# First-step weight splits moved from GpSimd to ScalarE and VectorE, and start-up loads reordered in the heads and conv phases

A Trainium2 kernel in raw Bass, reviewed for correctness before it was run.

## The reference

~~~python
import jax, jax.numpy as jnp
from jax import lax
import numpy as np
D_MODEL = 1024
BATCH = 1
SEQ = 1024
DEPTH = 1
DEC_BATCH = 8
DEC_SEQ = 8
PAST_LEN = 8192
PAGE_SIZE = 128
CONV_DIM = D_MODEL // 2
CONV_W = 3
GLA_HEADS = 4
GLA_DK = D_MODEL // 2
GLA_DV = D_MODEL
GLA_HEAD_K = GLA_DK // GLA_HEADS
GLA_HEAD_V = GLA_DV // GLA_HEADS
GLA_GATE_RANK = 16
GLA_GATE_TAU = 16.0
GLA_CHUNK = 16
PEER_HEADS = 8
PEER_NKEYS = 128
PEER_EXPERTS = PEER_NKEYS * PEER_NKEYS
PEER_QDIM = 256
PEER_HALF = PEER_QDIM // 2
PEER_TOPK = 16
PEER_BLOCK = 128
N_MOD = 6
EPS = 1e-6
IN_SIZES = (CONV_DIM, CONV_DIM, CONV_DIM, GLA_DK, GLA_DK, GLA_DV, GLA_DV, D_MODEL, D_MODEL, GLA_GATE_RANK)
W_IN_COLS = sum(IN_SIZES)
kernel_name = "hybrid_conv_gla_peer_decoder_step"
def rms_norm(x, w):
    x32 = x.astype(jnp.float32)
    y = x32 * lax.rsqrt(jnp.mean(x32 * x32, axis=-1, keepdims=True) + EPS)
    return (y * w.astype(jnp.float32)).astype(x.dtype)
def short_conv(u, buf, w, bias):
    t = u.shape[1]
    full = jnp.concatenate([buf.astype(u.dtype), u], axis=1)
    y = bias + w[CONV_W - 1] * full[:, CONV_W - 1:CONV_W - 1 + t]
    for i in range(CONV_W - 1):
        y = y + w[i] * full[:, i:i + t]
    return y, full[:, t:].astype(buf.dtype)
def gla_chunked(q, k, v, log_a, s0):
    b, t, h, _ = q.shape
    dv = v.shape[-1]
    n_chunks = -(-t // GLA_CHUNK)
    pad = n_chunks * GLA_CHUNK - t
    def prep(a):
        a = jnp.pad(a.astype(jnp.float32), ((0, 0), (0, pad), (0, 0), (0, 0)))
        return a.reshape(b, n_chunks, GLA_CHUNK, h, a.shape[-1]).transpose(1, 0, 3, 2, 4)
    qc, kc, vc, gc = prep(q), prep(k), prep(v), prep(log_a)
    causal = jnp.tril(jnp.ones((GLA_CHUNK, GLA_CHUNK), dtype=bool))[None, None, :, :, None]
    def step(s, inp):
        qi, ki, vi, gi = inp
        cum = jnp.cumsum(gi, axis=2)
        o_inter = jnp.einsum('bhcd,bhde->bhce', qi * jnp.exp(cum), s)
        rel = cum[:, :, :, None, :] - cum[:, :, None, :, :]
        decay = jnp.exp(jnp.where(causal, rel, -jnp.inf))
        scores = jnp.einsum('bhid,bhjd,bhijd->bhij', qi, ki, decay)
        o = o_inter + jnp.einsum('bhij,bhje->bhie', scores, vi)
        last = cum[:, :, -1:, :]
        s_new = jnp.exp(last[:, :, 0, :])[..., None] * s + jnp.einsum('bhjd,bhje->bhde', ki * jnp.exp(last - cum), vi)
        return s_new, o
    s_fin, o = lax.scan(step, s0.astype(jnp.float32), (qc, kc, vc, gc))
    o = o.transpose(1, 0, 3, 2, 4).reshape(b, n_chunks * GLA_CHUNK, h, dv)[:, :t]
    return o, s_fin
def mixer(h, conv_buf, gla_state, w_in, conv_w, conv_b, w_alpha, b_alpha, gla_norm_w, w_proj_a, w_proj_b, w_out):
    bsz, t, _ = h.shape
    points = [int(p) for p in np.cumsum(IN_SIZES)[:-1]]
    bg, cg, hin, q, k, v, r, ga, gb, alow = jnp.split(h @ w_in, points, axis=-1)
    y_conv, new_buf = short_conv(cg * hin, conv_buf, conv_w, conv_b)
    branch_a = (bg * y_conv) @ w_proj_a
    log_a = jax.nn.log_sigmoid((alow @ w_alpha + b_alpha).astype(jnp.float32)) / GLA_GATE_TAU
    qh = q.reshape(bsz, t, GLA_HEADS, GLA_HEAD_K) * (GLA_HEAD_K ** -0.5)
    kh = k.reshape(bsz, t, GLA_HEADS, GLA_HEAD_K)
    vh = v.reshape(bsz, t, GLA_HEADS, GLA_HEAD_V)
    ah = log_a.reshape(bsz, t, GLA_HEADS, GLA_HEAD_K)
    o, s_new = gla_chunked(qh, kh, vh, ah, gla_state)
    o = rms_norm(o.astype(h.dtype), gla_norm_w.reshape(GLA_HEADS, GLA_HEAD_V))
    o = o.reshape(bsz, t, GLA_DV) * jax.nn.silu(r)
    branch_b = o @ w_proj_b
    merged = jax.nn.sigmoid(ga) * branch_a + jax.nn.sigmoid(gb) * branch_b
    return merged @ w_out, new_buf, s_new.astype(gla_state.dtype)
def peer(h, wq, subkeys, u_tab, v_tab):
    b, t, d = h.shape
    n = b * t
    nb = -(-n // PEER_BLOCK)
    tokens = jnp.pad(h.reshape(n, d), ((0, nb * PEER_BLOCK - n), (0, 0))).reshape(nb, PEER_BLOCK, d)
    def block(xb):
        q = (xb @ wq).reshape(PEER_BLOCK, PEER_HEADS, 2, PEER_HALF)
        s = jnp.einsum('thpd,hpkd->thpk', q, subkeys)
        sv, si = lax.top_k(s, PEER_TOPK)
        cand = (sv[:, :, 0, :, None] + sv[:, :, 1, None, :]).reshape(PEER_BLOCK, PEER_HEADS, PEER_TOPK * PEER_TOPK)
        cand_id = (si[:, :, 0, :, None] * PEER_NKEYS + si[:, :, 1, None, :]).reshape(PEER_BLOCK, PEER_HEADS, PEER_TOPK * PEER_TOPK)
        top_v, top_i = lax.top_k(cand, PEER_TOPK)
        expert = jnp.take_along_axis(cand_id, top_i, axis=-1)
        gate = jax.nn.softmax(top_v.astype(jnp.float32), axis=-1).astype(xb.dtype)
        act = jax.nn.gelu(jnp.einsum('thkd,td->thk', u_tab[expert], xb))
        return jnp.einsum('thk,thkd->td', gate * act, v_tab[expert])
    out = lax.map(block, tokens)
    return out.reshape(nb * PEER_BLOCK, d)[:n].reshape(b, t, d)
def decoder_layer(x, c, conv_buf, gla_state, params):
    (n_mix_pre, n_mix_post, n_ffn_pre, n_ffn_post, w_ada, b_ada, w_in, conv_w, conv_b,
     w_alpha, b_alpha, gla_norm_w, w_proj_a, w_proj_b, w_out, peer_wq, peer_subkeys, peer_u, peer_v) = params
    mod = (jax.nn.silu(c) @ w_ada + b_ada)[:, None, :]
    sh1, sc1, g1, sh2, sc2, g2 = jnp.split(mod, N_MOD, axis=-1)
    h = rms_norm(x, n_mix_pre) * (1.0 + sc1) + sh1
    m, new_buf, new_state = mixer(h, conv_buf, gla_state, w_in, conv_w, conv_b, w_alpha, b_alpha,
                                  gla_norm_w, w_proj_a, w_proj_b, w_out)
    x = x + g1 * rms_norm(m, n_mix_post)
    h = rms_norm(x, n_ffn_pre) * (1.0 + sc2) + sh2
    x = x + g2 * rms_norm(peer(h, peer_wq, peer_subkeys, peer_u, peer_v), n_ffn_post)
    return x, new_buf, new_state
def setup_inputs(seed: int = 0) -> dict:
    key = jax.random.key(seed)
    ks = jax.random.split(key, 26)
    def nrm(k, shape, scale):
        return jax.random.normal(k, shape, jnp.float32) * scale
    def gain(k, width):
        return 1.0 + nrm(k, (DEPTH, width), 0.05)
    return {
        'x_prompt': nrm(ks[0], (BATCH, SEQ, D_MODEL), 1.0),
        'x_sample': nrm(ks[1], (DEC_BATCH, DEC_SEQ, D_MODEL), 1.0),
        'c_prompt': nrm(ks[2], (BATCH, D_MODEL), 1.0),
        'c_sample': nrm(ks[3], (DEC_BATCH, D_MODEL), 1.0),
        'state_conv': nrm(ks[4], (DEPTH, DEC_BATCH, CONV_W - 1, CONV_DIM), 1.0),
        'state_gla': nrm(ks[5], (DEPTH, DEC_BATCH, GLA_HEADS, GLA_HEAD_K, GLA_HEAD_V), 1.0),
        'norm_mix_pre': gain(ks[6], D_MODEL),
        'norm_mix_post': gain(ks[7], D_MODEL),
        'norm_ffn_pre': gain(ks[8], D_MODEL),
        'norm_ffn_post': gain(ks[9], D_MODEL),
        'w_ada': nrm(ks[10], (DEPTH, D_MODEL, N_MOD * D_MODEL), 0.5 * D_MODEL ** -0.5),
        'b_ada': nrm(ks[11], (DEPTH, N_MOD * D_MODEL), 0.02),
        'w_in': nrm(ks[12], (DEPTH, D_MODEL, W_IN_COLS), D_MODEL ** -0.5),
        'conv_w': nrm(ks[13], (DEPTH, CONV_W, CONV_DIM), CONV_W ** -0.5),
        'conv_b': nrm(ks[14], (DEPTH, CONV_DIM), 0.02),
        'w_alpha': nrm(ks[15], (DEPTH, GLA_GATE_RANK, GLA_DK), GLA_GATE_RANK ** -0.5),
        'b_alpha': nrm(ks[16], (DEPTH, GLA_DK), 0.1),
        'gla_norm_w': gain(ks[17], GLA_DV),
        'w_proj_a': nrm(ks[18], (DEPTH, CONV_DIM, D_MODEL), CONV_DIM ** -0.5),
        'w_proj_b': nrm(ks[19], (DEPTH, GLA_DV, D_MODEL), GLA_DV ** -0.5),
        'w_out': nrm(ks[20], (DEPTH, D_MODEL, D_MODEL), D_MODEL ** -0.5),
        'peer_wq': nrm(ks[21], (DEPTH, D_MODEL, PEER_HEADS * PEER_QDIM), D_MODEL ** -0.5),
        'peer_subkeys': nrm(ks[22], (DEPTH, PEER_HEADS, 2, PEER_NKEYS, PEER_HALF), PEER_HALF ** -0.5),
        'peer_u': nrm(ks[23], (DEPTH, PEER_EXPERTS, D_MODEL), D_MODEL ** -0.5),
        'peer_v': nrm(ks[24], (DEPTH, PEER_EXPERTS, D_MODEL), PEER_HEADS ** -0.5),
    }
def reference(x_prompt, x_sample, c_prompt, c_sample, state_conv, state_gla,
              norm_mix_pre, norm_mix_post, norm_ffn_pre, norm_ffn_post, w_ada, b_ada,
              w_in, conv_w, conv_b, w_alpha, b_alpha, gla_norm_w, w_proj_a, w_proj_b, w_out,
              peer_wq, peer_subkeys, peer_u, peer_v):
    yp, ys = x_prompt, x_sample
    conv_p, gla_p, conv_s, gla_s = [], [], [], []
    n_prompt = x_prompt.shape[0]
    for l in range(DEPTH):
        params = (norm_mix_pre[l], norm_mix_post[l], norm_ffn_pre[l], norm_ffn_post[l], w_ada[l], b_ada[l],
                  w_in[l], conv_w[l], conv_b[l], w_alpha[l], b_alpha[l], gla_norm_w[l],
                  w_proj_a[l], w_proj_b[l], w_out[l], peer_wq[l], peer_subkeys[l], peer_u[l], peer_v[l])
        buf0 = jnp.zeros((n_prompt, CONV_W - 1, CONV_DIM), state_conv.dtype)
        s0 = jnp.zeros((n_prompt, GLA_HEADS, GLA_HEAD_K, GLA_HEAD_V), state_gla.dtype)
        yp, bp, sp = decoder_layer(yp, c_prompt, buf0, s0, params)
        ys, bs, ss = decoder_layer(ys, c_sample, state_conv[l], state_gla[l], params)
        conv_p.append(bp)
        gla_p.append(sp)
        conv_s.append(bs)
        gla_s.append(ss)
    return (yp, ys, jnp.stack(conv_p), jnp.stack(gla_p), jnp.stack(conv_s), jnp.stack(gla_s))
_drawn_inputs = setup_inputs
def setup_inputs(seed=0):
    import zlib
    import numpy as np
    out = dict(_drawn_inputs(seed))
    spreads = {}
    factors = {'norm_ffn_post': 3.907, 'conv_b': 2.772}
    for name, (base, spread) in spreads.items():
        noise = np.random.default_rng([zlib.crc32(name.encode()), seed]).standard_normal(out[name].shape)
        drawn = base * np.exp(spread * noise) if base else spread * noise
        out[name] = __import__('jax').numpy.asarray(drawn.astype(out[name].dtype))
    for name, factor in factors.items():
        out[name] = (out[name] * factor).astype(out[name].dtype)
    return out
~~~

## The kernel before

This version passed the check below.

Parts that the change does not touch are left out, as marked.

~~~python
import numpy as np
import concourse.bass as bass
from concourse import mybir
from concourse.alu_op_type import AluOpType as ALU
from contextlib import ExitStack
F32 = mybir.dt.float32
F32R = mybir.dt.float32r
BF16 = mybir.dt.bfloat16
U32 = mybir.dt.uint32
ACT = mybir.ActivationFunctionType
AX = mybir.AxisListType
P = 128
D = 1024
KD = D // P
SEQ = 1024
NSEQ, LSEQ = 8, 8
T = SEQ + NSEQ * LSEQ
NC = 1 + NSEQ
NT = -(-T // P)
TAIL = T - (NT - 1) * P
NST = NT - 1 + NSEQ
TB = [(0, 384), (384, 384), (768, 320)]
CC = D // 2 // P
CW = 3
H, DK, DV = 4, 128, 256
RANK = 16
TAU = 16.0
LV = 7
PH, NK, TOPK = 8, 128, 16
HK = PH * TOPK
GB = 64
NGB = T // GB
CP = 4
NSTEP = NK // CP
PICK_CHUNKS = 3
GATE_CHUNKS = 6
EPS = 1e-6
LOWEST = -3.0e38
# ... lines 39 to 69 left out
class Scope:
# ... lines 71 to 80 left out
    def sb(self, name, shape, dt=F32):
        return self.tensors.enter_context(self.nc.sbuf_tensor(f"{self.name}_{name}", shape, dt))
    def ps(self, name, shape):
        return self.tensors.enter_context(self.nc.psum_tensor(f"{self.name}_{name}", shape, F32))
    def sem(self, name):
        self.sems.append(self.nc.alloc_semaphore(f"{self.name}_{name}"))
# ... lines 87 to 144 left out
def condition_phase(nc, A, G):
    with Scope(nc, "cond") as sc:
        WN = 512
        NL = 6 * D // WN
        NBUF = 3
# ... lines 150 to 165 left out
        PS = G["PS"]
        block = sc.block()
        NF = WN // P
# ... lines 169 to 255 left out
def heads_phase(nc, A, G):
    with Scope(nc, "gla") as sc:
        NW = 6
        NSLOT = 4
        SLOT = (0, 1, 2, 3, 0, 1)
# ... lines 261 to 274 left out
        E = sc.sb("E", [P, 2, LV + 2, P])
# ... lines 276 to 281 left out
        S = sc.sb("S", [P, DV])
        Ss = sc.sb("Ss", [P, NSEQ, DV])
        odd = Ss[:].rearrange("p s e -> p (s e)").rearrange("p (n l i) -> p n l i", n=2, i=P)
        Q2 = (sc.sb("Q", [P, LV, P]), odd[:, 0, 0:LV])
        K2 = (sc.sb("K", [P, LV + 1, P]), odd[:, 1, 0:LV + 1])
        sums, pairs = sc.sb("sums", [P, LV + 2, P], F32R), sc.sb("pairs", [P, LV + 1, P])
        sums_s, pairs_s = sc.sb("sums_s", [TAIL, LV + 2, TAIL], F32R), sc.sb("pairs_s", [TAIL, LV + 1, TAIL])
        SUMS, PAIRS = (sums, sums_s), (pairs, pairs_s)
        prod = soft[:, 0:LV + 1, :]
        kTs = E[0:TAIL, 1, 0:NSEQ, :]
        sg = v[:].rearrange("p t e -> p (t e)")[:, 0:2 * T].rearrange("p (e t) -> p e t", e=2)
        flat = soft[:].rearrange("p t d -> p (t d)")[:, 0:T]
        names = ("small_in low_ready low_mm q_mm k_mm q_out k_out z_mm z_min z_abs g_ready v_mm v_out r_mm r_out r_sig "
                 "e_mm e_exp qk s_mm s_red t_mm t_out o_mm o_out st_mm st_out kts st_in st_saved st_free "
                 "sq_ready sums own act_own scaled normed o_free ob_saved high low_part passed lw_high lw_low "
                 "logged rooted masked masks_set g_high").split()
        M = {n: sc.sem(n) for n in names}
        w_in = [sc.sem(f"w_in{b}") for b in range(2)]
        block = sc.block()
        bank = lambda b: PS[:, b]
        tiles = [(t, rows(t), 0 if t < NT - 1 else 1) for t in range(NT)]
        assert NT % 2
        @block.sync
        def _(sp):
            sp.sem_inc(M["st_free"], 1)
            sp.sem_inc(M["o_free"], 1)
            for dst, src in ((w_low, A["w_low"]), (w_alpha, A["w_alpha"]), (gnorm, A["gla_norm"]),
                             (seq_rows, A["seq_rows"]), (E[:, 0], A["mask_sums"][:, 0]), (pairs, A["mask_pairs"][:, 0]),
                             (E[0:TAIL, 1, :, 0:TAIL], A["mask_sums"][0:TAIL, 1, :, 0:TAIL]),
                             (pairs_s, A["mask_pairs"][0:TAIL, 1, :, 0:TAIL])):
                sp.dma_start(dst[:], src).then_inc(M["small_in"], 16)
            def bring(i, b):
                sp.dma_start(w[:, b % 2], A["w_heads"][i, b]).then_inc(w_in[b % 2], 16)
            for b in range(2):
                bring(0, b)
            for b in range(2, NW):
                sp.wait_ge(M["low_part"], b - 1)
                bring(0, b)
            def states(i):
                sp.wait_ge(M["s_mm"], NT * i + NT - 1)
                sp.dma_start(Ss[:], A["state"][i]).then_inc(M["st_in"], 16)
            def put(i):
                sp.wait_ge(M["st_out"], NST * (i + 1))
                sp.dma_start(A["out_gla_p"][i], S[:]).then_inc(M["st_saved"], 16)
# ... lines 326 to 337 left out
                    sp.wait_ge(M["low_part"], NW * i + b - 1)
                    bring(i, b)
                sp.wait_ge(M["ob_saved"], 16 * i)
                sp.sem_inc(M["o_free"], 1)
            states(H - 1)
            put(H - 1)
            sp.wait_ge(M["ob_saved"], 16 * H)
        @block.gpsimd
        def _(pool):
            pool.wait_ge(M["small_in"], 128)
            split(nc, pool, lw_hi[:], lw_lo[:], w_low[:], M["lw_high"], M["lw_low"], 1)
            with pool.Fori(0, H) as i:
                for b in range(NW):
                    pool.wait_ge(w_in[b % 2], 16 * (NW // 2 * i + b // 2) + 16)
                    if b < 2:
                        pool.wait_ge(M["r_mm"], 6 * i + 3 * b + 3)
                    elif b < 4:
                        pool.wait_ge(M["v_mm"], NT * i + NT)
                    else:
                        pool.wait_ge((M["q_mm"], M["k_mm"])[b - 4], 3 * i + 3)
                    pool.sem_inc(M["passed"], 1)
                    split(nc, pool, w_hi[:, SLOT[b]], w_lo[:, SLOT[b]], w[:, b % 2], M["high"], M["low_part"], NW * i + b + 1)
        @block.tensor
        def _(pe):
# ... lines 362 to 364 left out
            for b, (t0, n) in enumerate(TB):
                for kk in range(KD):
# ... lines 367 to 369 left out
                    last = nc.tensor.matmul(PS[0:RANK, b, 0:n], lw_lo[:, kk, :], hi, start=False, stop=(kk == KD - 1))
            last.then_inc(M["low_mm"], 1)
            pe.wait_ge(M["low_ready"], 1)
            with pe.Fori(0, H) as i:
                pe.wait_ge(M["low_part"], NW * i + 1)
                for last in project3(nc, [bank(0), bank(1), bank(2)], w_hi[:, 0], w_lo[:, 0], h_hi, h_lo, KD):
                    last.then_inc(M["q_mm"], 1)
                pe.wait_ge(M["low_part"], NW * i + 2)
                pe.wait_ge(M["rooted"], i + 1)
                for last in project3(nc, [bank(3), bank(4), bank(5)], w_hi[:, 1], w_lo[:, 1], h_hi, h_lo, KD):
                    last.then_inc(M["k_mm"], 1)
                pe.wait_ge(M["q_out"], 3 * i + 3)
                for t, n, _ in tiles:
                    last = nc.tensor.matmul(PS[:, t // 4, t % 4 * DK:(t % 4 + 1) * DK],
                                            low[:, t * P:(t + 1) * P], w_alpha[:, bass.ds(i * DK, DK)],
                                            start=True, stop=True)
                last.then_inc(M["z_mm"], 1)
                pe.wait_ge(M["low_part"], NW * i + 4)
                pe.wait_ge(M["k_out"], 3 * i + 3)
                for t, n, _ in tiles:
                    if t >= 3:
                        pe.wait_ge(M["v_out"], NT * i + t - 2)
                    out = PS[0:n, 3 + t % 3, 0:DV]
                    for kk in range(KD):
# ... lines 394 to 396 left out
                        last = nc.tensor.matmul(out, lo, w_hi[:, 2:4, kk, :], start=False, stop=(kk == KD - 1))
                    last.then_inc(M["v_mm"], 1)
                pe.wait_ge(M["z_abs"], 2 * i + 2)
                for b in range(2):
# ... lines 401 to 417 left out
                def results(t, n, kind):
# ... lines 419 to 431 left out
                    nc.tensor.matmul(PS[:, 7, 0:DV], kT[0:n, :], v[0:n, t, :],
                                     start=True, stop=True).then_inc(M["st_mm"], 1)
                exponents(*tiles[0])
                exponents(*tiles[1])
                for t, n, kind in tiles:
                    Q, K = Q2[t % 2], K2[t % 2]
# ... lines 438 to 468 left out
                for s in range(NSEQ):
                    pe.wait_ge(M["st_out"], NST * i + NT - 1 + max(s - 1, 0))
                    nc.tensor.matmul(PS[:, 7 if s % 2 else 4, 0:DV], kTs[:, s, :], v[0:n, t, :],
                                     start=True, stop=True).then_inc(M["st_mm"], 1)
                pe.wait_ge(M["sq_ready"], i + 1)
                pe.wait_ge(M["st_out"], NST * (i + 1))
                for b, (t0, n) in enumerate(TB):
                    for e, src in enumerate((q, k)):
                        last = nc.tensor.matmul(PS[:, 3 + b, 0:n], G["ones"][:, :], src[:, t0:t0 + n],
                                                start=(e == 0), stop=(e == 1))
                last.then_inc(M["sums"], 1)
        @block.scalar
        def _(act):
            act.sem_inc(M["rooted"], 1)
            act.wait_ge(M["small_in"], 128)
            nc.scalar.activation(sums[:], E[:, 0], ACT.Copy).then_inc(M["masks_set"], 1)
            nc.scalar.activation(sums_s[:], E[0:TAIL, 1, :, 0:TAIL], ACT.Copy).then_inc(M["masks_set"], 1)
            act.wait_ge(M["masks_set"], 2)
            with act.Fori(0, H) as i:
                for b, (t0, n) in enumerate(TB):
                    act.wait_ge(M["q_mm"], 3 * i + 1 + b)
                    nc.scalar.activation(q[:, t0:t0 + n], PS[:, b, 0:n], ACT.Copy,
                                         scale=float(DK) ** -0.5).then_inc(M["q_out"], 1)
                steps = Steps(act, M["act_own"], 4 * i)
                act.wait_ge(M["z_min"], 2 * i + 2)
                full = PS[:, 0:2, :].rearrange("p b (t d) -> p (b t) d", d=DK)
                nc.scalar.activation(soft[:, 0:NT - 1, :], full, ACT.Abs).then_inc(M["z_abs"], 1)
                nc.scalar.activation(soft[0:TAIL, NT - 1, :], PS[0:TAIL, 2, 0:DK], ACT.Abs).then_inc(M["z_abs"], 1)
                act.wait_ge(M["z_abs"], 2 * i + 2)
                for part in (soft[:, 0:NT - 1, :], soft[0:TAIL, NT - 1, :]):
                    steps(nc.scalar.activation(part, part, ACT.Exp, scale=-1.0))
                for n, part in ((P, soft[:, 0:NT - 1, :]), (TAIL, soft[0:TAIL, NT - 1, :])):
                    steps(nc.scalar.activation(part, part, ACT.Ln, bias=G["one"][0:n, 0:1]))
                for t, n, _ in tiles:
                    act.wait_ge(M["v_mm"], NT * i + t + 1 + NT)
                    nc.scalar.activation(v[0:n, t, :], PS[0:n, 3 + t % 3, 0:DV], ACT.Copy).then_inc(M["v_out"], 1)
                    if t == 3:
                        act.wait_ge(M["g_ready"], 4 * i + 2)
                        nc.scalar.activation(g_hi[:, 0:NT - 1, :], soft[:, 0:NT - 1, :], ACT.Copy).then_inc(M["g_high"], 1)
                        nc.scalar.activation(g_hi[0:TAIL, NT - 1, :], soft[0:TAIL, NT - 1, :],
                                             ACT.Copy).then_inc(M["g_high"], 1)
                for b in range(6):
                    act.wait_ge(M["r_mm"], 6 * i + b + 1 + 6)
                    t0, n = TB[b % 3]
                    nc.scalar.activation(r[:, b // 3, t0:t0 + n], PS[:, b, 0:n], ACT.Copy).then_inc(M["r_out"], 1)
                def exps(t, n, kind):
                    act.wait_ge(M["e_mm"], NT * i + t + 1)
# ... lines 516 to 518 left out
                    dst = E[:, t % 2].rearrange("p (b l) i -> p b l i", l=3)[:, :, :, 0:n]
                    nc.scalar.activation(dst, src, ACT.Exp).then_inc(M["e_exp"], 1)
                def output(t, n, kind):
                    act.wait_ge(M["o_mm"], NT * i + t + 1)
                    if t == 0:
                        act.wait_ge(M["o_free"], i + 1)
                    nc.scalar.activation(o[:, :, t * P:t * P + n],
                                         PS[:, 6, 0:2 * P].rearrange("p (e i) -> p e i", e=2)[:, :, 0:n],
                                         ACT.Copy).then_inc(M["o_out"], 1)
                exps(*tiles[0])
                exps(*tiles[1])
                for t, n, kind in tiles:
# ... lines 531 to 533 left out
                    act.wait_ge(M["t_mm"], NT * i + t + 1)
                    nc.scalar.activation(kT[0:n, :], PS[0:n, 5, 0:DK], ACT.Copy).then_inc(M["t_out"], 1)
                    if t + 2 < NT:
                        exps(*tiles[t + 2])
                output(*tiles[NT - 1])
                act.wait_ge(M["o_out"], NT * i + NT)
                nc.scalar.activation(q[:, :], o[:, 0, :], ACT.Square)
                nc.scalar.activation(k[:, :], o[:, 1, :], ACT.Square).then_inc(M["sq_ready"], 1)
                act.wait_ge(M["sums"], i + 1)
                norm_roots(nc, act, {"logged": M["logged"], "rooted": M["rooted"]}, [bank(3), bank(4), bank(5)], flat,
                           G["eps"], DV, 3 * i)
                act.wait_ge(M["st_mm"], NST * (i + 1))
                nc.scalar.activation(sg, r[:], ACT.Sigmoid).then_inc(M["r_sig"], 1)
        @block.vector
        def _(dve):
            dve.wait_ge(M["small_in"], 128)
            nc.vector.memset(low[:, :], 1.0).then_inc(M["own"], 1)
            dve.wait_ge(M["own"], 1)
            dve.wait_ge(M["low_mm"], 1)
            for b, (t0, n) in enumerate(TB):
                last = nc.vector.tensor_copy(low[0:RANK, t0:t0 + n], PS[0:RANK, b, 0:n])
            last.then_inc(M["low_ready"], 1)
            OWN = 4
            with dve.Fori(0, H) as i:
                step = Steps(dve, M["own"], OWN * i + 1)
                for b, (t0, n) in enumerate(TB):
                    dve.wait_ge(M["k_mm"], 3 * i + 1 + b)
                    nc.vector.tensor_copy(k[:, t0:t0 + n], PS[:, 3 + b, 0:n]).then_inc(M["k_out"], 1)
                dve.wait_ge(M["z_mm"], i + 1)
                full = PS[:, 0:2, :].rearrange("p b (t d) -> p (b t) d", d=DK)
                nc.vector.tensor_scalar(least[:, 0:NT - 1, :], full, 0.0, 1.0 / TAU, ALU.min, ALU.mult).then_inc(M["z_min"], 1)
                nc.vector.tensor_scalar(least[0:TAIL, NT - 1, :], PS[0:TAIL, 2, 0:DK], 0.0, 1.0 / TAU,
                                        ALU.min, ALU.mult).then_inc(M["z_min"], 1)
                dve.wait_ge(M["z_min"], 2 * i + 2)
                dve.wait_ge(M["act_own"], 4 * i + 4)
                parts = [tuple(a[0:n, t] for a in (soft, least, g_hi, g_lo))
                         for n, t in ((P, slice(0, NT - 1)), (TAIL, slice(NT - 1, NT)))]
                for gg, low_z, _, _ in parts:
                    nc.vector.scalar_tensor_tensor(out=gg, in0=gg, scalar=-1.0 / TAU, in1=low_z, op0=ALU.mult,
                                                   op1=ALU.add).then_inc(M["g_ready"], 1)
                dve.wait_ge(M["g_high"], 2 * i + 2)
                for gg, _, hi, lo in parts:
                    nc.vector.tensor_tensor(lo, gg, hi.bitcast(F32), ALU.subtract).then_inc(M["g_ready"], 1)
                dve.wait_ge(M["g_ready"], 4 * i + 4)
                def decay(t, n, kind):
                    tok, Et, Q, K = slice(t * P, t * P + n), E[:, t % 2], Q2[t % 2], K2[t % 2]
# ... lines 580 to 630 left out
                for e in range(2):
                    step(nc.vector.tensor_tensor(o[:, e, :], o[:, e, :], flat, ALU.mult))
                dve.wait_ge(M["r_sig"], i + 1)
                for e in range(2):
                    step(nc.vector.tensor_tensor(r[:, e, :], r[:, e, :], sg[:, e, :], ALU.mult))
# ... lines 636 to 639 left out
class Weights:
    def __init__(self, sc, blocks, used, sources):
        self.n, self.used, self.sources = blocks, used, sources
        self.raw = sc.sb("w", [P, blocks, KD, P])
        self.hi, self.lo = sc.sb("w_hi", [P, blocks, KD, P], F32R), sc.sb("w_lo", [P, blocks, KD, P], F32R)
        self.high, self.low, self.passed = sc.sem("w_high"), sc.sem("w_low"), sc.sem("w_passed")
        self.landed = [sc.sem(f"w_in{b}") for b in range(blocks)]
    def bring(self, sp, steps, between=None):
        def step(i, later=True):
            for b, src in enumerate(self.sources):
                if later:
                    sp.wait_ge(self.low, self.n * (i - 1) + b + 1)
                nk = src(0).shape[1]
                sp.dma_start(self.raw[:, b, 0:nk], src(i)).then_inc(self.landed[b], 16)
        step(0, later=False)
        if between is not None:
            between(sp)
        with sp.Fori(1, steps) as i:
            step(i)
    def split(self, nc, pool, steps):
        def step(i, later=True):
            for b, src in enumerate(self.sources):
                nk = src(0).shape[1]
                pool.wait_ge(self.landed[b], 16 * i + 16)
                if later:
                    sem, first, more = self.used(b)
                    pool.wait_ge(sem, more * (i - 1) + first)
                pool.sem_inc(self.passed, 1)
                split(nc, pool, self.hi[:, b, 0:nk], self.lo[:, b, 0:nk], self.raw[:, b, 0:nk], self.high, self.low,
                      self.n * i + b + 1)
        step(0, later=False)
        with pool.Fori(1, steps) as i:
            step(i)
    def project(self, nc, pe, i, b, banks, rhs_hi, rhs_lo, nk=KD):
        pe.wait_ge(self.low, self.n * i + b + 1)
        return project3(nc, banks, self.hi[:, b], self.lo[:, b], rhs_hi, rhs_lo, nk)
def split_inputs(nc, sc, tag, hi, lo, raw, source, chunks):
    slots = raw.shape[1]
    landed = [sc.sem(f"{tag}_in{b}") for b in range(slots)]
    high, low = sc.sem(f"{tag}_high"), sc.sem(f"{tag}_low")
    def fetch(sp):
        for k in range(chunks):
            if k >= slots:
                sp.wait_ge(low, k - slots + 1)
            sp.dma_start(raw[:, k % slots, :], source(k)).then_inc(landed[k % slots], 16)
    def highs(act):
        for k in range(chunks):
            act.wait_ge(landed[k % slots], 16 * (k // slots) + 16)
            nc.scalar.activation(hi[:, k, :], raw[:, k % slots, :], ACT.Copy).then_inc(high, 1)
    def lows(dve):
        for k in range(chunks):
            dve.wait_ge(high, k + 1)
            nc.vector.tensor_tensor(lo[:, k, :], raw[:, k % slots, :], hi[:, k, :].bitcast(F32), ALU.subtract).then_inc(low, 1)
    return fetch, highs, lows, low
def conv_phase(nc, A, G):
    with Scope(nc, "conv") as sc:
        NB = 6
        PS = G["PS"]
# ... lines 698 to 703 left out
        last_p, last_s = sc.sb("last_p", [P, CC, CW - 1]), sc.sb("last_s", [P, CC, NSEQ, CW - 1])
        small_in, c_mm, h_mm, b_mm, c_out, u_out, b_out, conv_out, own, saved = (sc.sem(n) for n in (
            "small_in c_mm h_mm b_mm c_out u_out b_out conv_out own saved").split())
        w = Weights(sc, 3, lambda b: ((c_mm, h_mm, b_mm)[b], 3, 3), [lambda i, b=b: A["w_conv"][i, b] for b in range(3)])
        block = sc.block()
        sets = lambda n: [PS[:, 3 * (n % 2) + b] for b in range(3)]
        OPS = 3 + 2 * CW
        @block.sync
        def _(sp):
            for dst, src in ((taps, A["conv_w"]), (cbias, A["conv_b"]), (past, A["conv_state"])):
                sp.dma_start(dst[:], src).then_inc(small_in, 16)
            w.bring(sp, CC)
            sp.wait_ge(conv_out, CC + 1)
            sp.dma_start(A["out_conv_p"], last_p[:]).then_inc(saved, 16)
            sp.dma_start(A["out_conv_s"], last_s[:]).then_inc(saved, 16)
            sp.dma_start(A["a_in"], a_in[:]).then_inc(saved, 16)
            sp.wait_ge(saved, 48)
        @block.gpsimd
        def _(pool):
            w.split(nc, pool, CC)
        @block.tensor
# ... lines 725 to 730 left out
                    elif kind == 1:
                        pe.wait_ge(b_out, 6 * i + 3 * c + 3)
                    else:
                        pe.wait_ge(c_out, 6 * i + 3 * c + 3)
                    for last in w.project(nc, pe, 2 * i + c, kind, sets(n), G["h_hi"], G["h_lo"]):
                        last.then_inc((c_mm, h_mm, b_mm)[kind], 1)
        @block.scalar
        def _(act):
            act.sem_inc(b_out, 3)
            with act.Fori(0, CC // 2) as i:
                for n in (0, 2, 3, 5):
                    c = n // 3
                    mm, out, dst = (c_mm, c_out, cg) if n % 3 == 0 else (b_mm, b_out, bg)
                    if n % 3 == 0:
                        act.wait_ge(u_out, 6 * i + 3 * c + 3)
                    else:
                        act.wait_ge(conv_out, 2 * i + c + 1)
                    for b, (t0, m) in enumerate(TB):
                        act.wait_ge(mm, 6 * i + 3 * c + b + 1)
                        nc.scalar.activation(dst[:, t0:t0 + m], sets(n)[b][:, 0:m], ACT.Copy).then_inc(out, 1)
        @block.vector
        def _(dve):
            dve.sem_inc(u_out, 3)
            dve.sem_inc(conv_out, 1)
            dve.wait_ge(small_in, 48)
            step = Steps(dve, own)
            step(nc.vector.memset(up[:, 0:CW - 1], 0.0))
            with dve.Fori(0, CC // 2) as i:
                step = Steps(dve, own, 2 * OPS * i + 1)
                for c in range(2):
                    ch = bass.ds(2 * i + c, 1)
                    step(nc.vector.tensor_copy(us[:, :, 0:CW - 1], past[:, ch].rearrange("p a s w -> p (a s) w")))
                    for b, (t0, m) in enumerate(TB):
                        dve.wait_ge(h_mm, 6 * i + 3 * c + b + 1)
# ... lines 765 to 789 left out
def gate_phase(nc, A, G):
    with Scope(nc, "side") as sc:
        PS = G["PS"]
# ... lines 793 to 805 left out
        def _(pe):
            with pe.Fori(0, KD) as i:
                for n in range(2):
                    pe.wait_ge(out, 6 * i + 3 * n + 3)
                    for last in w.project(nc, pe, i, n, sets(n), G["h_hi"], G["h_lo"]):
                        last.then_inc(mm, 1)
        @block.scalar
        def _(act):
            act.sem_inc(out, 6)
            with act.Fori(0, KD // 2) as i:
                for par in range(2):
                    for n in range(2):
                        for b, (t0, m) in enumerate(TB):
                            act.wait_ge(mm, 12 * i + 6 * par + 3 * n + b + 1)
                            if n == 0 and b == 0:
                                act.wait_ge(free, 2 * i + par + 1)
                            nc.scalar.activation(sig[:, par, n, t0:t0 + m], sets(n)[b][:, 0:m], ACT.Sigmoid).then_inc(out, 1)
                    act.wait_ge(out, 12 * i + 6 * par + 12)
                    act.dma_start(A["sig"][2 * i + par], sig[:, par]).then_inc(saved[par], 16)
        @block.vector
        def _(dve):
            dve.sem_inc(free, 2)
            with dve.Fori(0, KD // 2) as i:
                for par in range(2):
                    dve.wait_ge(saved[par], 16 * i + 16)
                    dve.sem_inc(free, 1)
def merge_phase(nc, A, G):
    with Scope(nc, "merge") as sc:
        PS, merged = G["PS"], G["merged"]
        raw = sc.sb("raw", [P, 4, T])
        a_hi, a_lo = sc.sb("a_hi", [P, CC, T], F32R), sc.sb("a_lo", [P, CC, T], F32R)
        b_hi, b_lo = G["h_hi"], G["h_lo"]
# ... lines 838 to 854 left out
        def _(pe):
            with pe.Fori(0, KD) as i:
                for n, (x_hi, x_lo, nk) in enumerate(((a_hi, a_lo, CC), (b_hi, b_lo, KD))):
                    pe.wait_ge(low, (CC, CC + KD)[n])
                    pe.wait_ge(part, 6 * i + 3 * n + 3)
                    for last in w.project(nc, pe, i, n, sets(n), x_hi, x_lo, nk):
                        last.then_inc(mm, 1)
        @block.scalar
        def _(act):
            highs(act)
            with act.Fori(0, KD) as i:
                act.wait_ge(part, 6 * i + 6)
                act.dma_start(sig[:], A["sig"][i]).then_inc(sig_in, 16)
        @block.vector
        def _(dve):
            dve.sem_inc(part, 6)
            lows(dve)
            with dve.Fori(0, KD) as i:
                dve.wait_ge(sig_in, 16 * i + 16)
                for n in range(2):
                    for b, (t0, m) in enumerate(TB):
                        dve.wait_ge(mm, 6 * i + 3 * n + b + 1)
                        nc.vector.tensor_tensor(parts[:, n, t0:t0 + m], sets(n)[b][:, 0:m], sig[:, n, t0:t0 + m],
                                                ALU.mult).then_inc(part, 1)
                dve.wait_ge(part, 6 * i + 12)
                nc.vector.tensor_tensor(merged[:, bass.ds(i, 1)].rearrange("p a t -> p (a t)"), parts[:, 0, :], parts[:, 1, :],
                                        ALU.add).then_inc(done, 1)
                dve.wait_ge(done, i + 1)
class _Joined:
    def __init__(self, first, second, n):
        self.first, self.second, self.n = first, second, n
    def __getitem__(self, at):
        p, k, t = at
        return self.first[p, k, t] if k < self.n else self.second[p, k - self.n, t]
def out_phase(nc, A, G):
    with Scope(nc, "out") as sc:
        NB = 2
# ... lines 892 to 914 left out
        def _(pool):
            w.split(nc, pool, KD // NB)
            for k in range(KD):
                pool.wait_ge(high, KD + k + 1)
                nc.gpsimd.tensor_tensor(m_lo[:, k, :], m[:, k, :], m_hi[:, k, :].bitcast(F32), ALU.subtract)
        @block.tensor
# ... lines 921 to 925 left out
                    for last in w.project(nc, pe, i, n, sets(n), m_hi, m_lo):
                        last.then_inc(mm, 1)
            pe.wait_ge(m_out, 6 + 3 * KD)
            norm_sums(nc, pe, n1, G["ones"], sq, sets(0))
            norm_sums(nc, pe, n2, G["ones"], sq, sets(1))
        @block.scalar
        def _(act):
            act.sem_inc(m_out, 6)
            for k in range(KD):
                nc.scalar.activation(m_hi[:, k, :], merged[:, k, :], ACT.Copy).then_inc(high, 1)
            with act.Fori(0, KD // NB) as i:
                for n in range(NB):
                    for b, (t0, q) in enumerate(TB):
                        act.wait_ge(mm, 6 * i + 3 * n + b + 1)
                        nc.scalar.activation(m[:, bass.ds(2 * i + n, 1), t0:t0 + q].rearrange("p a t -> p (a t)"),
                                             sets(n)[b][:, 0:q], ACT.Copy).then_inc(m_out, 1)
            act.wait_ge(m_out, 6 + 3 * KD)
            norm_squares(nc, act, n1, m, sq)
            act.wait_ge(n1["summed"], KD)
            norm_roots(nc, act, n1, sets(0), root, G["eps"])
            norm_squares(nc, act, n2, x, sq, x2_done)
            act.wait_ge(n2["summed"], KD)
            norm_roots(nc, act, n2, sets(1), root, G["eps"])
            for k in range(KD):
                act.wait_ge(h2_done, k + 1)
                nc.scalar.activation(m_hi[:, k, :], m[:, k, :], ACT.Copy).then_inc(high, 1)
        @block.vector
        def _(dve):
            step = Steps(dve, own)
            for k in range(KD):
                dve.wait_ge(high, k + 1)
                nc.vector.tensor_tensor(m_lo[:, k, :], merged[:, k, :], m_hi[:, k, :].bitcast(F32),
                                        ALU.subtract).then_inc(low, 1)
            dve.wait_ge(x_in, 16 * KD)
            dve.wait_ge(n1["rooted"], 1)
            residual(nc, step, x, m, root, tmp, G["gate"][:, 0], x2_done)
            dve.wait_ge(n2["rooted"], 1)
            modulate(nc, step, m, x, root, tmp, G["gain"][:, 1], G["shift"][:, 1], h2_done)
def stream_weights(sp, steps, w, w_in, used, sources):
    for b, src in enumerate(sources):
        sp.dma_start(w[:, b, 0:src(0).shape[1]], src(0)).then_inc(w_in[b], 16)
    with sp.Fori(1, steps) as i:
        for b, src in enumerate(sources):
            mm, first, more = used(b)
            sp.wait_ge(mm, more * (i - 1) + first)
            sp.dma_start(w[:, b, 0:src(0).shape[1]], src(i)).then_inc(w_in[b], 16)
def keys_phase(nc, A, G):
    with Scope(nc, "keys") as sc:
        NB = 2
        PS = G["PS"]
# ... lines 976 to 988 left out
        SB = ((6, 0), (1, 3))
        pairbank = lambda n: (PS[:, 6:8, :], PS[:, 1:3, :])[n].rearrange("p b (t d) -> p (b t) d", d=NK)
        lone = lambda n: PS[0:TAIL, (0, 3)[n], 0:NK]
        OPS = 5
# ... lines 993 to 996 left out
        def _(pe):
            pe.wait_ge(sub_in, 16)
            with pe.Fori(0, PH) as i:
                for n in range(NB):
                    pe.wait_ge(low, NB * i + n + 1)
                    pe.wait_ge(s_out, 4 * i + 4)
                    for last in project3(nc, sets(n), w_hi[:, n], w_lo[:, n], h_hi, h_lo, KD):
                        last.then_inc(q_mm, 1)
                for n in range(NB):
                    pe.wait_ge(q_out, 6 * i + (3, 6)[n])
                    for t in range(NT):
                        out = pairbank(n)[:, t, :] if t < NT - 1 else lone(n)
                        last = nc.tensor.matmul(out, qT[:, n, t * P:t * P + rows(t)],
                                                sub[:, bass.ds(2 * i + n, 1), :].rearrange("p a k -> p (a k)"),
                                                start=True, stop=True)
                    last.then_inc(s_mm, 1)
        @block.gpsimd
        def _(pool):
            with pool.Fori(0, PH) as i:
                for n in range(NB):
                    pool.wait_ge(w_in[n], 16 * i + 16)
                    pool.wait_ge(q_free, NB * i + n + 1)
                    pool.sem_inc(passed_pool, 1)
                    split(nc, pool, w_hi[:, n], w_lo[:, n], w[:, n], high, low, NB * i + n + 1)
        @block.scalar
        def _(act):
            act.dma_start(sub[:], A["subkeys"]).then_inc(sub_in, 16)
            act.sem_inc(s_out, 4)
            act.sem_inc(q_free, 2)
            with act.Fori(0, PH) as i:
                for n in range(NB):
                    for b, (t0, m) in enumerate(TB):
                        act.wait_ge(q_mm, 6 * i + 3 * n + b + 1)
                        nc.scalar.activation(qT[:, n, t0:t0 + m], sets(n)[b][:, 0:m], ACT.Copy).then_inc(q_out, 1)
                    act.sem_inc(q_free, 1)
                for n in range(NB):
                    act.wait_ge(s_mm, 2 * i + n + 1)
                    act.wait_ge(listed, 2 * i + n + 1)
                    nc.scalar.activation(s1[:, n, 0:NT - 1, :], pairbank(n), ACT.Copy).then_inc(s_out, 1)
                    nc.scalar.activation(s1[0:TAIL, n, NT - 1, :], lone(n), ACT.Copy).then_inc(s_out, 1)
        @block.vector
        def _(dve):
            dve.sem_inc(listed, 2)
            step = Steps(dve, own)
            step(nc.vector.memset(G["best"][:], 0.0))
            step(nc.vector.memset(G["place"][:], 0.0))
            with dve.Fori(0, PH) as i:
                for n in range(NB):
                    step = Steps(dve, own, OPS * (NB * i + n) + 2)
                    dve.wait_ge(s_out, 4 * i + 2 * n + 6)
                    dve.sem_inc(passed, 1)
                    for t in range(NT):
                        last = nc.vector.max(best[0:rows(t), t, 0:8], s1[0:rows(t), n, t, :])
# ... lines 1050 to 1067 left out
class Hidden:
    def __init__(self, sc, A, G, slots, banks, first):
        self.A, self.G, self.slots, self.banks, self.first, self.PS = A, G, slots, banks, first, G["PS"]
        self.u = sc.sb("u", [P, slots, KD, P])
# ... lines 1072 to 1076 left out
        self.saved = [sc.sem(f"saved_{b}") for b in range(slots)]
    def bring(self, sp, n, slot, turn, reuse=True):
        if reuse:
            sp.wait_ge(self.low, n - self.slots + 1)
        sp.dma_start(self.u[:, slot], self.A["u"][self.first + n]).then_inc(self.u_in[slot], 16)
    def split(self, nc, pool, n, slot, turn):
        pool.wait_ge(self.u_in[slot], 16 * turn + 16)
# ... lines 1084 to 1116 left out
def pick_phase(nc, A, G):
    with Scope(nc, "pick") as sc:
        PS = G["PS"]
# ... lines 1120 to 1128 left out
        NS = PICK_CHUNKS
        hid = Hidden(sc, A, G, NS, (1, 2, 3), 0)
        block = sc.block()
        OPS = 18
# ... lines 1133 to 1228 left out
def gates_phase(nc, A, G):
    with Scope(nc, "gates") as sc:
        PS, routeT = G["PS"], G["routeT"]
        NG, TG = 4, 4
# ... lines 1233 to 1241 left out
        NB = 4
        hid = Hidden(sc, A, G, 2, (4, 5, 6), PICK_CHUNKS * NT - 1)
        block = sc.block()
        PER = GB // TG
# ... lines 1246 to 1341 left out
def experts_phase(nc, A, G):
    with Scope(nc, "exp") as sc:
# ... lines 1344 to 1352 left out
        NW, NV, NBANK = CP * len(TB), KD * len(TB), 8
# ... lines 1354 to 1496 left out
def hybrid_decoder(nc, A):
    with Scope(nc, "all") as top:
        G = {"PS": top.ps("PS", [P, 8, 512])}
# ... lines 1500 to 1562 left out
_OUTS = {"out_y": (P, KD, T), "out_conv_p": (P, CC, CW - 1), "out_conv_s": (P, CC, NSEQ, CW - 1),
         "out_gla_p": (H, DK, DV), "out_gla_s": (H, DK, NSEQ, DV)}
_SCRATCH = {"ob": (H, P, 2, T), "a_in": (P, CC, T), "sig": (KD, P, 2, T), "x2": (P, KD, T), "gm": (NGB, P, NK, GB), "hid": (NK, P, T)}
def kernel(**inputs):
# ... lines 1567 to 1570 left out
    for name, a in arrange(inputs).items():
        arrays[f"in_{name}"] = a
        A[name] = nc.dram_tensor(f"in_{name}", a.shape, F32, kind="ExternalInput").ap()
    for name, shape in _OUTS.items():
        A[name] = nc.dram_tensor(name, shape, F32, kind="ExternalOutput").ap()
    for name, shape in _SCRATCH.items():
        A[name] = nc.dram_tensor(f"scratch_{name}", shape, F32, kind="Internal").ap()
# ... lines 1578 to 1586 left out
~~~

## The change

The change shortens the start of each projection phase. In the `Weights` class and in keys the first weight blocks are split into high and low parts by ScalarE (`first_highs` in the class) and VectorE (`first_lows`), and GpSimd takes over from step 1. In the heads phase `w_low` gets its own semaphore `low_in`, so its split can begin before the masks and other small inputs land. The first weight blocks are also requested ahead of those small loads there, and in the conv phase as well.

~~~diff
--- before.py
+++ after.py
@@ -290,9 +290,9 @@
         prod = soft[:, 0:LV + 1, :]
         kTs = E[0:TAIL, 1, 0:NSEQ, :]
         sg = v[:].rearrange("p t e -> p (t e)")[:, 0:2 * T].rearrange("p (e t) -> p e t", e=2)
         flat = soft[:].rearrange("p t d -> p (t d)")[:, 0:T]
-        names = ("small_in low_ready low_mm q_mm k_mm q_out k_out z_mm z_min z_abs g_ready v_mm v_out r_mm r_out r_sig "
+        names = ("small_in low_in low_ready low_mm q_mm k_mm q_out k_out z_mm z_min z_abs g_ready v_mm v_out r_mm r_out r_sig "
                  "e_mm e_exp qk s_mm s_red t_mm t_out o_mm o_out st_mm st_out kts st_in st_saved st_free "
                  "sq_ready sums own act_own scaled normed o_free ob_saved high low_part passed lw_high lw_low "
                  "logged rooted masked masks_set g_high").split()
         M = {n: sc.sem(n) for n in names}
@@ -304,17 +304,18 @@
         @block.sync
         def _(sp):
             sp.sem_inc(M["st_free"], 1)
             sp.sem_inc(M["o_free"], 1)
-            for dst, src in ((w_low, A["w_low"]), (w_alpha, A["w_alpha"]), (gnorm, A["gla_norm"]),
+            sp.dma_start(w_low, A["w_low"]).then_inc(M["low_in"], 16)
+            def bring(i, b):
+                sp.dma_start(w[:, b % 2], A["w_heads"][i, b]).then_inc(w_in[b % 2], 16)
+            for b in range(2):
+                bring(0, b)
+            for dst, src in ((w_alpha, A["w_alpha"]), (gnorm, A["gla_norm"]),
                              (seq_rows, A["seq_rows"]), (E[:, 0], A["mask_sums"][:, 0]), (pairs, A["mask_pairs"][:, 0]),
                              (E[0:TAIL, 1, :, 0:TAIL], A["mask_sums"][0:TAIL, 1, :, 0:TAIL]),
                              (pairs_s, A["mask_pairs"][0:TAIL, 1, :, 0:TAIL])):
                 sp.dma_start(dst[:], src).then_inc(M["small_in"], 16)
-            def bring(i, b):
-                sp.dma_start(w[:, b % 2], A["w_heads"][i, b]).then_inc(w_in[b % 2], 16)
-            for b in range(2):
-                bring(0, b)
             for b in range(2, NW):
                 sp.wait_ge(M["low_part"], b - 1)
                 bring(0, b)
             def states(i):
@@ -343,9 +344,9 @@
             put(H - 1)
             sp.wait_ge(M["ob_saved"], 16 * H)
         @block.gpsimd
         def _(pool):
-            pool.wait_ge(M["small_in"], 128)
+            pool.wait_ge(M["low_in"], 16)
             split(nc, pool, lw_hi[:], lw_lo[:], w_low[:], M["lw_high"], M["lw_low"], 1)
             with pool.Fori(0, H) as i:
                 for b in range(NW):
                     pool.wait_ge(w_in[b % 2], 16 * (NW // 2 * i + b // 2) + 16)
@@ -479,9 +480,9 @@
                 last.then_inc(M["sums"], 1)
         @block.scalar
         def _(act):
             act.sem_inc(M["rooted"], 1)
-            act.wait_ge(M["small_in"], 128)
+            act.wait_ge(M["small_in"], 112)
             nc.scalar.activation(sums[:], E[:, 0], ACT.Copy).then_inc(M["masks_set"], 1)
             nc.scalar.activation(sums_s[:], E[0:TAIL, 1, :, 0:TAIL], ACT.Copy).then_inc(M["masks_set"], 1)
             act.wait_ge(M["masks_set"], 2)
             with act.Fori(0, H) as i:
@@ -545,9 +546,9 @@
                 act.wait_ge(M["st_mm"], NST * (i + 1))
                 nc.scalar.activation(sg, r[:], ACT.Sigmoid).then_inc(M["r_sig"], 1)
         @block.vector
         def _(dve):
-            dve.wait_ge(M["small_in"], 128)
+            dve.wait_ge(M["small_in"], 112)
             nc.vector.memset(low[:, :], 1.0).then_inc(M["own"], 1)
             dve.wait_ge(M["own"], 1)
             dve.wait_ge(M["low_mm"], 1)
             for b, (t0, n) in enumerate(TB):
@@ -655,22 +656,29 @@
         if between is not None:
             between(sp)
         with sp.Fori(1, steps) as i:
             step(i)
+    def first_highs(self, nc, act):
+        for b, src in enumerate(self.sources):
+            nk = src(0).shape[1]
+            act.wait_ge(self.landed[b], 16)
+            nc.scalar.activation(self.hi[:, b, 0:nk], self.raw[:, b, 0:nk], ACT.Copy).then_inc(self.high, 1)
+    def first_lows(self, nc, dve):
+        for b, src in enumerate(self.sources):
+            nk = src(0).shape[1]
+            dve.wait_ge(self.high, b + 1)
+            nc.vector.tensor_tensor(self.lo[:, b, 0:nk], self.raw[:, b, 0:nk], self.hi[:, b, 0:nk].bitcast(F32),
+                                    ALU.subtract).then_inc(self.low, 1)
     def split(self, nc, pool, steps):
-        def step(i, later=True):
+        with pool.Fori(1, steps) as i:
             for b, src in enumerate(self.sources):
                 nk = src(0).shape[1]
                 pool.wait_ge(self.landed[b], 16 * i + 16)
-                if later:
-                    sem, first, more = self.used(b)
-                    pool.wait_ge(sem, more * (i - 1) + first)
+                sem, first, more = self.used(b)
+                pool.wait_ge(sem, more * (i - 1) + first)
                 pool.sem_inc(self.passed, 1)
                 split(nc, pool, self.hi[:, b, 0:nk], self.lo[:, b, 0:nk], self.raw[:, b, 0:nk], self.high, self.low,
                       self.n * i + b + 1)
-        step(0, later=False)
-        with pool.Fori(1, steps) as i:
-            step(i)
     def project(self, nc, pe, i, b, banks, rhs_hi, rhs_lo, nk=KD):
         pe.wait_ge(self.low, self.n * i + b + 1)
         return project3(nc, banks, self.hi[:, b], self.lo[:, b], rhs_hi, rhs_lo, nk)
 def split_inputs(nc, sc, tag, hi, lo, raw, source, chunks):
@@ -709,11 +717,12 @@
         sets = lambda n: [PS[:, 3 * (n % 2) + b] for b in range(3)]
         OPS = 3 + 2 * CW
         @block.sync
         def _(sp):
-            for dst, src in ((taps, A["conv_w"]), (cbias, A["conv_b"]), (past, A["conv_state"])):
-                sp.dma_start(dst[:], src).then_inc(small_in, 16)
-            w.bring(sp, CC)
+            def small(sp):
+                for dst, src in ((taps, A["conv_w"]), (cbias, A["conv_b"]), (past, A["conv_state"])):
+                    sp.dma_start(dst[:], src).then_inc(small_in, 16)
+            w.bring(sp, CC, between=small)
             sp.wait_ge(conv_out, CC + 1)
             sp.dma_start(A["out_conv_p"], last_p[:]).then_inc(saved, 16)
             sp.dma_start(A["out_conv_s"], last_s[:]).then_inc(saved, 16)
             sp.dma_start(A["a_in"], a_in[:]).then_inc(saved, 16)
@@ -736,8 +745,9 @@
                         last.then_inc((c_mm, h_mm, b_mm)[kind], 1)
         @block.scalar
         def _(act):
             act.sem_inc(b_out, 3)
+            w.first_highs(nc, act)
             with act.Fori(0, CC // 2) as i:
                 for n in (0, 2, 3, 5):
                     c = n // 3
                     mm, out, dst = (c_mm, c_out, cg) if n % 3 == 0 else (b_mm, b_out, bg)
@@ -751,8 +761,9 @@
         @block.vector
         def _(dve):
             dve.sem_inc(u_out, 3)
             dve.sem_inc(conv_out, 1)
+            w.first_lows(nc, dve)
             dve.wait_ge(small_in, 48)
             step = Steps(dve, own)
             step(nc.vector.memset(up[:, 0:CW - 1], 0.0))
             with dve.Fori(0, CC // 2) as i:
@@ -811,8 +822,9 @@
                         last.then_inc(mm, 1)
         @block.scalar
         def _(act):
             act.sem_inc(out, 6)
+            w.first_highs(nc, act)
             with act.Fori(0, KD // 2) as i:
                 for par in range(2):
                     for n in range(2):
                         for b, (t0, m) in enumerate(TB):
@@ -824,8 +836,9 @@
                     act.dma_start(A["sig"][2 * i + par], sig[:, par]).then_inc(saved[par], 16)
         @block.vector
         def _(dve):
             dve.sem_inc(free, 2)
+            w.first_lows(nc, dve)
             with dve.Fori(0, KD // 2) as i:
                 for par in range(2):
                     dve.wait_ge(saved[par], 16 * i + 16)
                     dve.sem_inc(free, 1)
@@ -860,15 +873,17 @@
                     for last in w.project(nc, pe, i, n, sets(n), x_hi, x_lo, nk):
                         last.then_inc(mm, 1)
         @block.scalar
         def _(act):
+            w.first_highs(nc, act)
             highs(act)
             with act.Fori(0, KD) as i:
                 act.wait_ge(part, 6 * i + 6)
                 act.dma_start(sig[:], A["sig"][i]).then_inc(sig_in, 16)
         @block.vector
         def _(dve):
             dve.sem_inc(part, 6)
+            w.first_lows(nc, dve)
             lows(dve)
             with dve.Fori(0, KD) as i:
                 dve.wait_ge(sig_in, 16 * i + 16)
                 for n in range(2):
@@ -931,8 +946,10 @@
         @block.scalar
         def _(act):
             act.sem_inc(m_out, 6)
             for k in range(KD):
+                if k == KD // 2:
+                    w.first_highs(nc, act)
                 nc.scalar.activation(m_hi[:, k, :], merged[:, k, :], ACT.Copy).then_inc(high, 1)
             with act.Fori(0, KD // NB) as i:
                 for n in range(NB):
                     for b, (t0, q) in enumerate(TB):
@@ -952,8 +969,10 @@
         @block.vector
         def _(dve):
             step = Steps(dve, own)
             for k in range(KD):
+                if k == KD // 2:
+                    w.first_lows(nc, dve)
                 dve.wait_ge(high, k + 1)
                 nc.vector.tensor_tensor(m_lo[:, k, :], merged[:, k, :], m_hi[:, k, :].bitcast(F32),
                                         ALU.subtract).then_inc(low, 1)
             dve.wait_ge(x_in, 16 * KD)
@@ -1011,9 +1030,9 @@
                                                 start=True, stop=True)
                     last.then_inc(s_mm, 1)
         @block.gpsimd
         def _(pool):
-            with pool.Fori(0, PH) as i:
+            with pool.Fori(1, PH) as i:
                 for n in range(NB):
                     pool.wait_ge(w_in[n], 16 * i + 16)
                     pool.wait_ge(q_free, NB * i + n + 1)
                     pool.sem_inc(passed_pool, 1)
@@ -1022,8 +1041,11 @@
         def _(act):
             act.dma_start(sub[:], A["subkeys"]).then_inc(sub_in, 16)
             act.sem_inc(s_out, 4)
             act.sem_inc(q_free, 2)
+            for n in range(NB):
+                act.wait_ge(w_in[n], 16)
+                nc.scalar.activation(w_hi[:, n], w[:, n], ACT.Copy).then_inc(high, 1)
             with act.Fori(0, PH) as i:
                 for n in range(NB):
                     for b, (t0, m) in enumerate(TB):
                         act.wait_ge(q_mm, 6 * i + 3 * n + b + 1)
@@ -1036,8 +1058,11 @@
                     nc.scalar.activation(s1[0:TAIL, n, NT - 1, :], lone(n), ACT.Copy).then_inc(s_out, 1)
         @block.vector
         def _(dve):
             dve.sem_inc(listed, 2)
+            for n in range(NB):
+                dve.wait_ge(high, n + 1)
+                nc.vector.tensor_tensor(w_lo[:, n], w[:, n], w_hi[:, n].bitcast(F32), ALU.subtract).then_inc(low, 1)
             step = Steps(dve, own)
             step(nc.vector.memset(G["best"][:], 0.0))
             step(nc.vector.memset(G["place"][:], 0.0))
             with dve.Fori(0, PH) as i:
~~~

## The check

The check is the build for the chip, then a run in the instruction-level simulator with its race detector on. The run must end, and the outputs must be finite and agree with the reference within bounds. The ways it can end:

A. it passes
B. a data race: two accesses to the same memory (SBUF, PSUM or DRAM) that nothing orders, a PSUM bank conflict among them
C. a semaphore race: a wait that different increments can meet, or an increment or clear that is not ordered with a wait and can change what the wait sees
D. deadlock or hang: instructions wait on each other for ever, whether the build finds the cycle, the simulator stops, or the run times out
E. NaN or inf turns up in an output or on the way
F. wrong values: finite, but they differ from the reference by more than the check allows
G. a read of memory that was never written or still holds another tile's data, or an access out of bounds
H. the build refuses the kernel: no space, an operand or instruction that the hardware rules do not allow, or a check of the builder such as low-precision accumulation
I. the chip stops the program with an error

## The review, before the run

**Heads phase.** Seven loads remain on `small_in`: `w_alpha`, `gnorm`, `seq_rows`, two parts of `E`, `pairs` and `pairs_s`. 7 × 16 = 112, which matches both new waits. GpSimd's first split reads only `w_low`, covered by `low_in` ≥ 16. PE reads `w_alpha` after `low_ready`, which VectorE raises after its `small_in` wait. Moving `bring(0, b)` earlier breaks nothing, because those loads had no wait before either.

One spelling is odd: `sp.dma_start(w_low, A["w_low"])` drops the `[:]` that the loop had. If `w_low` is a bare handle, the builder could refuse it. Its definition is not shown.

**Data of the first split.** `first_highs` waits `landed[b]` ≥ 16. `first_lows` waits `high` ≥ b + 1 and reads `raw` after ScalarE has seen it land. The reload of `raw[:, b]` waits on `low`. The operations and dtypes match `split_inputs`, so the numerics are safe.

**Start-up order.** In conv the weights are issued before the small loads, so no engine starves. Merge is safe if its input fetch runs as `between`; otherwise ScalarE would wait for weights that SP has not issued. Those lines are hidden.

**Who increments `high` and `low`.** This deserves the least trust. Before the change GpSimd made every increment of both, in order, so the count identified the block. Now ScalarE makes the first n increments of `high`, VectorE the first n of `low`, and GpSimd the rest. That is sound only if GpSimd's first increment is ordered after all n of the others.

Gate phase, n = 2:
- VectorE finishes block 0, so `low` = 1.
- SP's step 1 waits only `low` ≥ 1 and reloads block 0, so `landed[0]` can reach 32.
- PE's first `project` needs `low` ≥ 1 and `out` ≥ 3. The latter is given by `act.sem_inc(out, 6)` ahead of `first_highs`. PE then raises the matmul count for block 0.
- GpSimd at i = 1, b = 0 waits for `landed[0]` ≥ 32 and for block 0's matmuls. It then copies into `hi[:, 0]` and increments `high`.

Nothing in that chain includes ScalarE's copy of block 1. VectorE's `dve.wait_ge(self.high, b + 1)` with b = 1 needs 2. ScalarE's block 1 can meet it, and so can ScalarE's block 0 plus GpSimd's step 1. In the second case VectorE would read `hi[:, 1]` unwritten.

`low` has the same fault. PE's `pe.wait_ge(self.low, self.n * i + b + 1)` for step 0, block 1 can be met by VectorE's second increment or by GpSimd's first. GpSimd's wait on `high` proves ScalarE's copies are done, but not VectorE's subtraction of block 1.

Conv has the same hole with n = 3. `c_mm` ≥ 3 needs only block 0, since `u_out` is pre-raised by VectorE before `first_lows`.

Keys has it on `low`. `q_free` ≥ 3 comes from ScalarE after block 0's projection, without VectorE's subtraction of n = 1. PE's wait `low` ≥ 2 is then ambiguous.

Merge looks closed: PE waits for input lows that VectorE issues after `first_lows`. Out is probably closed the same way, with `first_lows` placed at `KD // 2`.

In normal timing the 72 matmuls of a three-bank projection make the early increment improbable, so values would likely be right. An ordering-based detector still sees two engines incrementing one semaphore with no order against an intermediate wait. Every other semaphore whose increments are visible gets its counted increments from one engine, or is waited at its full total.

**Chances.** A 0.17, B 0.04, C 0.61, D 0.03, E 0.01, F 0.01, G 0.02, H 0.10, I 0.01.

Forecast: C

## The result

The version failed with a semaphore race.

~~~text
SemaphoreRace: Pool (I-2425) increments semaphore 110:conv_w_high from 3 to 4 and is not ordered after DVE (I-3000)'s wait for it >= 2, which can be met by Activation (I-2935) (incremented it to 2) and also by this update: on hardware the wait may pass after either.
~~~

## The repair

A later version passed the same check. Against the failing version:

~~~diff
--- before.py
+++ after.py
@@ -663,18 +663,19 @@
             act.wait_ge(self.landed[b], 16)
             nc.scalar.activation(self.hi[:, b, 0:nk], self.raw[:, b, 0:nk], ACT.Copy).then_inc(self.high, 1)
     def first_lows(self, nc, dve):
         for b, src in enumerate(self.sources):
             nk = src(0).shape[1]
             dve.wait_ge(self.high, b + 1)
             nc.vector.tensor_tensor(self.lo[:, b, 0:nk], self.raw[:, b, 0:nk], self.hi[:, b, 0:nk].bitcast(F32),
                                     ALU.subtract).then_inc(self.low, 1)
     def split(self, nc, pool, steps):
+        pool.wait_ge(self.low, self.n)
         with pool.Fori(1, steps) as i:
             for b, src in enumerate(self.sources):
                 nk = src(0).shape[1]
                 pool.wait_ge(self.landed[b], 16 * i + 16)
                 sem, first, more = self.used(b)
                 pool.wait_ge(sem, more * (i - 1) + first)
                 pool.sem_inc(self.passed, 1)
                 split(nc, pool, self.hi[:, b, 0:nk], self.lo[:, b, 0:nk], self.raw[:, b, 0:nk], self.high, self.low,
                       self.n * i + b + 1)
@@ -1025,18 +1026,19 @@
                     pe.wait_ge(q_out, 6 * i + (3, 6)[n])
                     for t in range(NT):
                         out = pairbank(n)[:, t, :] if t < NT - 1 else lone(n)
                         last = nc.tensor.matmul(out, qT[:, n, t * P:t * P + rows(t)],
                                                 sub[:, bass.ds(2 * i + n, 1), :].rearrange("p a k -> p (a k)"),
                                                 start=True, stop=True)
                     last.then_inc(s_mm, 1)
         @block.gpsimd
         def _(pool):
+            pool.wait_ge(low, NB)
             with pool.Fori(1, PH) as i:
                 for n in range(NB):
                     pool.wait_ge(w_in[n], 16 * i + 16)
                     pool.wait_ge(q_free, NB * i + n + 1)
                     pool.sem_inc(passed_pool, 1)
                     split(nc, pool, w_hi[:, n], w_lo[:, n], w[:, n], high, low, NB * i + n + 1)
         @block.scalar
         def _(act):
             act.dma_start(sub[:], A["subkeys"]).then_inc(sub_in, 16)
~~~

## Which parts matter

Each of these was run through the same check:

- only the part of the repair at lines 672 to 672 (from `with pool.Fori(1, steps) as i:`) of the failing version: failed with a semaphore race ("SemaphoreRace: Pool (I-4953) increments semaphore 110:keys_high from 2 to 3 and is not ordered after DVE (I-5030)'s wait for it >= 2, which can be met by Activation (I-4974) (incremented it to 2) and also by this update: on hardware the wait may pass after either.")
- only the part of the repair at lines 1034 to 1034 (from `with pool.Fori(1, PH) as i:`) of the failing version: failed with a semaphore race, as before

## Why

**The fault.** The change gives the semaphore `high` two incrementers. In `first_highs`, ScalarE copies each first block and ends with `.then_inc(self.high, 1)`. From step 1, GpSimd's `split` increments the same semaphore. VectorE consumes intermediate counts in `first_lows`: `dve.wait_ge(self.high, b + 1)`.

**The message by numbers.** The conv phase has n = 3 blocks. ScalarE takes `conv_w_high` to 1, 2 and 3. VectorE's wait for ≥ 2 is the one for b = 1, meant for ScalarE's copy of block 1. GpSimd's first split is i = 1, b = 0, whose target is `self.n * i + b + 1` = 4. That is the increment "from 3 to 4".

GpSimd reaches it after two waits.
- `pool.wait_ge(self.landed[b], 16 * i + 16)` needs 32 on block 0. SP's reload for step 1 waits only for `low` ≥ 1.
- `used(0)` is `c_mm` with count 3, met by the first projection. That projection waits for `low` ≥ 1.

Of VectorE's subtractions, both need only the first, as far as the printed lines show; PE's other wait before that projection is among the lines left out. So the wait for ≥ 1 is ordered before GpSimd's increment, and the wait for ≥ 2 is not. In the run ScalarE met it. Nothing forbids ScalarE's first increment plus GpSimd's first making 2 while block 1 is uncopied. VectorE would then subtract an unwritten `hi[:, 1]`.

By the printed lines, `low` has the same defect, though the body of the `split` function that raises it is left out. VectorE makes its first n increments and GpSimd the rest, while PE and SP wait on intermediate counts. No tool message shows that half.

**Keys phase.** The same hand-over is written out by hand there, with NB = 2. With only the `Weights` part of the repair, the check fails on `keys_high` "from 2 to 3" against VectorE's wait for ≥ 2. GpSimd's i = 1, n = 0 target is `NB * i + n + 1` = 3, which is that increment.

**The repair.** It adds two lines: `pool.wait_ge(self.low, self.n)` in `split` and `pool.wait_ge(low, NB)` in keys. Before its first split GpSimd has incremented neither semaphore, so only VectorE's increments can meet these waits. VectorE's last one follows all of its own waits on `high`, which in turn need all of ScalarE's increments.

GpSimd's first increment of `high` therefore comes after every VectorE wait on `high`. Its first increment of `low` takes it past n, so the counts up to n belong to VectorE alone. This is a cure: the count names the block again.

The runs of parts decide that both lines are needed. The `Weights` line alone moves the failure to keys. The keys line alone fails as before.

**Unrelated lines.** The repair leaves untouched the `low_in` semaphore, the waits for 112, the earlier `bring(0, b)`, `between=small`, and `sp.dma_start(w_low, A["w_low"])`. All of them are in the version that passed.

**Not settled.** The printed code does not fully show why keys is reported on `high`. ScalarE issues both copies before the `act.sem_inc(q_free, 1)` that GpSimd needs. One reading that fits is that this standalone increment does not wait for earlier copies to complete. The Trainium skill's PSUM page says a sequencer instruction waits only for earlier ones to be dispatched. No run isolates the gate, merge or out phase.

## On a chip

Yes, it could do harm, though the timing makes it unlikely: if ScalarE's copy of block 1 came so late that block 0's reload, the first projection and GpSimd's copy all came first, VectorE could form `lo` from an uncopied `hi[:, 1]` and the sums could be wrong with no error. This rests on the code; no chip run is shown.

## The review in hindsight

The review was right, and for the reported reason. The deciding step was to ask who increments `high` and `low` after the hand-over, then walk back from GpSimd's first increment: "Nothing in that chain includes ScalarE's copy of block 1." It worked the numbers in the gate phase and said that conv has the same hole with n = 3, which is where the tool stopped.

Its keys paragraph was incomplete. It said "Keys has it on `low`" and argued only that `q_free` ≥ 3 comes without VectorE's second subtraction. The partial repair failed on `keys_high`. Setting the line `dve.wait_ge(high, n + 1)` against the same chain would have shown that VectorE's wait for 2 is no more ordered before GpSimd's increment than the subtraction is.

The doubt about the bare `w_low` came to nothing, since the line stands in the version that passed. "72 matmuls" and the claim about `u_out` in conv rest on lines left out above, but the forecast did not depend on either.

## What to carry to other kernels

When the first trips of a loop move to another engine but keep the loop's counting semaphores, list the incrementers of each semaphore again. A wait for an intermediate count names its block only if the later incrementer cannot increment before the earlier one has made that count; the tool's message asks that the later increment be ordered after the wait itself. Check what the later engine waits for before its first trip, and on which semaphore: here the repair waits for the full hand-over count of `low`, whose last hand-over increment follows every VectorE wait on `high`. Look for hand-written copies of the same pattern: here the shared class and the keys phase each needed their own wait.
